# A change to a kernel

A Trainium2 kernel in Tile. Each change is traced through the code before it is run; then its result is given, and at the end why.

## The inputs

From the reference program:

~~~python
D_MODEL = 1024
BATCH = 1
SEQ = 512
DEPTH = 2
CHUNK = 64
N_A_LAYERS = max(1, DEPTH // 2)
N_B_LAYERS = DEPTH - N_A_LAYERS
A_HEADS = 16
A_HEAD_DIM = D_MODEL // A_HEADS
A_LEFT_CHUNKS = 8
A_BAND = (A_LEFT_CHUNKS + 1) * CHUNK
A_MAX_REL = 2 * CHUNK
B_HEADS = 16
B_NOPE_DIM = 64
B_ROPE_DIM = 32
B_V_DIM = 64
B_Q_LORA = 384
B_KV_LORA = 256
ROPE_THETA = 10000.0
Q_BLOCK = 128
FFN_DIM = 2816
CONV_WIDTH = 3
NORM_EPS = 1e-6
NEG_INF = -1e30
DEPTH_2 = 1
EPS = 1e-6
DA_HEADS = 8
DA_HEAD_DIM = 64
DA_WIDTH = DA_HEADS * 2 * DA_HEAD_DIM
ML_HEADS = 4
ML_WIDTH = D_MODEL
ML_HEAD_DIM = ML_WIDTH // ML_HEADS
CONV_WIDTH_2 = 4
D_FF = 2816
FFN_RES = 0.5
N_MOD = 9
_drawn_inputs = setup_inputs
def setup_inputs(seed=0):
    out = dict(first_inputs(seed))
    for name, value in second_inputs(seed + 1).items():
        if name != "x":
            out[name + "_2"] = value
    return out
def setup_inputs(seed=0):
    import zlib
    import numpy as np
    out = dict(_drawn_inputs(seed))
    spreads = {}
    factors = {'norm1_g': 8.0,
     'norm2_g': 5.805,
     'kv_mod_b': 8.0,
     'kv_norm_g': 8.0,
     'b_kv_lat_norm_g': 8.0,
     'b_q_norm_g': 8.0,
     'f_conv_b': 6.303,
     'final_g': 2.865,
     'lambda_q1_2': 45.939,
     'lambda_k1_2': 64.0,
     'lambda_q2_2': 14.592,
     'g_subln_2': 50.846,
     'conv_b_2': 8.0,
     'ml_skip_2': 95.714,
     'g_mlnorm_2': 79.021,
     'g_ff2_2': 11.09,
     'g_ff1_2': 5.992}
    for name, (base, spread) in spreads.items():
        noise = np.random.default_rng([zlib.crc32(name.encode()), seed]).standard_normal(out[name].shape)
        drawn = base * np.exp(spread * noise) if base else spread * noise
        out[name] = __import__('jax').numpy.asarray(drawn.astype(out[name].dtype))
    for name, factor in factors.items():
        out[name] = (out[name] * factor).astype(out[name].dtype)
    return out
~~~

## The kernel

This version passes the check below. Parts that the changes do not touch are left out, as marked.

~~~python
import math
from contextlib import ExitStack
import numpy as np
import concourse.bass as bass
import concourse.tile as tile
from concourse import mybir
from concourse.masks import make_identity
from concourse._compat import with_exitstack
F32 = mybir.dt.float32
F32R = mybir.dt.float32r
I32 = mybir.dt.int32
AF = mybir.ActivationFunctionType
ALU = mybir.AluOpType
PSUM = bass.MemoryType.PSUM
T = 512
P = 128
# ... lines 17 to 19 left out
KF = 22
# ... lines 21 to 27 left out
_COLS = [
    ("mod_b0", 48), ("norm1_g0", 8), ("mod_b1", 48), ("kv_mod_b", 16), ("b_ada", 72),
    ("norm1_g1", 8), ("norm2_g0", 8), ("norm2_g1", 8),
# ... lines 31 to 42 left out
def _blocks(w):
    k, n = w.shape
    return np.ascontiguousarray(
        w.reshape(k // P, P, n // P, P).transpose(2, 1, 0, 3).reshape(n // P, P, k)
    )
def _group(b, g):
    n, p, k = b.shape
    return np.ascontiguousarray(b.reshape(n // g, g, p, k).transpose(0, 2, 1, 3).reshape(n // g, p, g * k))
def _slab(w, cols, kts):
    k, n = w.shape
    a = w.reshape(k // P // kts, kts, P, n // cols, cols).transpose(3, 0, 2, 1, 4)
    return np.ascontiguousarray(a.reshape(n // cols, k // P // kts, P, kts * cols))
def _tail(w):
    return _group(_blocks(w[-TAIL * P:]), 4)
def _rows(w, k0, k1, g):
    return _group(_blocks(w[k0 * P:k1 * P]), g)
# ... lines 59 to 63 left out
def _consts():
# ... lines 65 to 73 left out
    dcos = np.cos(ang.astype(np.float64)).astype(np.float32).T[freq]
    dsin = np.sin(ang.astype(np.float64)).astype(np.float32).T[freq] * sign[:, None]
    ropec = np.ascontiguousarray(np.stack([dcos, dsin]))
    t = np.arange(T)
    first = (t % CH) == 0
    scanm = np.ascontiguousarray(np.stack([
# ... lines 80 to 96 left out
    return dict(ropec=ropec, scanm=scanm, slr=np.ascontiguousarray(np.stack([sl, sr])),
                pl=np.ascontiguousarray(pl.reshape(4, 7 * P)), tri=np.ascontiguousarray(tri)), invf, dcm
def layout(i):
    i = {k: np.asarray(v) for k, v in i.items()}
    o, invf, dcm = _consts()
    o["x"] = np.ascontiguousarray(i["x"][0].T.reshape(KD, P, T))
    o["c"] = np.ascontiguousarray(np.concatenate([i["c"], i["c_2"]], 0))
    o["pos"] = np.ascontiguousarray(i["positions"].reshape(1, T))
    o["mod"] = np.ascontiguousarray(np.concatenate(
        [w.T.reshape(-1, P, D) for w in (i["mod_w"][0], i["mod_w"][1], i["kv_mod_w"], i["w_ada_2"][0])], 0))
    vec = {
        "mod_b0": i["mod_b"][0], "mod_b1": i["mod_b"][1], "kv_mod_b": i["kv_mod_b"], "b_ada": i["b_ada_2"][0],
        "norm1_g0": i["norm1_g"][0], "norm1_g1": i["norm1_g"][1], "norm2_g0": i["norm2_g"][0],
        "norm2_g1": i["norm2_g"][1], "kv_norm_g": i["kv_norm_g"], "lat_g": i["b_kv_lat_norm_g"],
# ... lines 111 to 115 left out
        "b_if": np.concatenate([i["b_if_2"][0], np.zeros(P - 8, np.float32)]), "dcm": dcm.T.reshape(-1),
    }
    o["par"] = np.ascontiguousarray(
        np.concatenate([vec[n].reshape(w, P).T for n, w in _COLS], 1).astype(np.float32))
    wqkv = i["a_wqkv"][0]
    bq, bk = _blocks(wqkv[:, :1024]), _blocks(wqkv[:, 1024:2048])
    o["wqk"] = np.ascontiguousarray(np.stack([bq, bk], 1).reshape(16, P, D))
    o["wv"] = np.ascontiguousarray(wqkv[:, 2048:].reshape(KD, P, 1024))
    rel = np.clip(np.arange(P)[:, None] - (np.arange(T)[None, :] - 384), -128, 128) + 128
    o["bias"] = np.ascontiguousarray(i["a_rel_bias"][0][:, rel])
    o["wo"], o["wot"] = _rows(i["a_wo"][0], 0, 6, 1), _tail(i["a_wo"][0])
    for l in range(2):
        o[f"fin{l}"] = _blocks(i["f_win"][l])
        _down(o, f"fout{l}", i["f_wout"][l])
    o["wdkv"] = _blocks(i["b_wdkv"])
# ... lines 131 to 137 stand in the diff
    for n in (1, 2):
        o[f"w{n}g"] = _blocks(i[f"w{n}_gate_2"][0])
        o[f"w{n}u"] = _blocks(i[f"w{n}_up_2"][0])
        _down(o, f"w{n}d", i[f"w{n}_down_2"][0])
    win = i["w_in_2"][0]
    perm = np.concatenate([np.r_[0:16, 32:48, 16:32, 48:64] + 64 * j for j in range(16)])
    dq, dk = _blocks(win[:, :1024][:, perm]), _blocks(win[:, 1024:2048][:, perm])
    o["dqk"] = np.ascontiguousarray(np.stack([dq, dk], 1).reshape(16, P, D))
    o["dv"] = _slab(win[:, 2048:3072], 256, 4)
    for j, n in enumerate(("wxm", "wop", "wga", "wgb")):
        o[n] = _blocks(win[:, 3072 + 1024 * j: 4096 + 1024 * j])
    for n in ("q", "k", "v"):
        w = i[f"w_m{n}_2"][0]
        o[f"wm{n}"] = np.ascontiguousarray(np.stack([_group(_blocks(w[h]), 2)[0] for h in range(4)]))
    wif = i["w_if_2"][0].reshape(3, 4, 2, P, 8).transpose(3, 0, 1, 2, 4)
    o["wif"] = np.ascontiguousarray(wif.reshape(P, 24, 8))
    o["wpa"] = _blocks(i["w_proj_a_2"][0])
    o["wpb"] = _blocks(i["w_proj_b_2"][0])
    o["wout"], o["woutt"] = _rows(i["w_out_2"][0], 0, 6, 1), _tail(i["w_out_2"][0])
    o["lam"] = np.ascontiguousarray(np.concatenate(
        [i[f"lambda_{n}_2"] for n in ("q1", "k1", "q2", "k2")], 0))
    return o
FULL = slice(0, T)
HALVES = (slice(0, T // 2), slice(T // 2, T))
class _Norm:
    def __init__(self, k, gs, sh):
        self.k, self.gs, self.sh = k, gs, sh
        self.accs = [k.tmp(tag="acc", bufs=3) for _ in range(2)]
        self.r, self.t = k.norm_tmps()
        self.u = [k.hl(k.gp, "u", 16) for _ in range(KD)]
    def stat(self, j, cs, fast=False):
# ... lines 169 to 188 left out
class _Norm2(_Norm):
    def __init__(self, k, g, gs, sh):
# ... lines 191 to 194 left out
        self.accs2 = [self.accs.pop(), k.tmp(tag="acc", bufs=3)]
        self.r1 = k.tmp(tag="rr", bufs=2)
# ... lines 197 to 205 left out
        ps = k.colsum([(a, k.epsones) for a in self.accs] + [(a, k.ones) for a in self.accs2], cs)
        k.rsqrt(self.r, ps, D, cs, self.t, eps=(k.eps2, EPS * EPS))
# ... lines 208 to 211 left out
        for cs in HALVES:
# ... lines 213 to 216 left out
class _NormOut(_Norm):
    def __init__(self, k, g):
        self.k, self.g = k, g
        self.accs = [k.tmp(tag="acc", bufs=3) for _ in range(2)]
# ... lines 221 to 227 left out
class _K:
# ... lines 229 to 232 left out
        self.gp = pool("gp")
        self.ps = pool("ps", space=PSUM)
# ... lines 235 to 238 left out
    def tmp(self, shape=(P, T), dt=F32, tag="tmp", bufs=6):
        return self.gp.tile(list(shape), dt, tag=tag, bufs=bufs, name=tag)
    def pg(self, n=T, tag="g"):
        return self.ps.tile([P, n], F32, tag=tag, bufs={"g": 3, "s": 2, "t": 2, "o": 1}[tag], name="ps_" + tag)
    def wload(self, ap, n=1024):
        nc = self.nc
        r = self.gp.tile([P, 1024], F32, tag="wr", bufs=4, name="wr")
        nc.sync.dma_start(r[:, :n], ap)
        h = self.gp.tile([P, 1024], F32R, tag="wh", bufs=3, name="wh")
        l = self.gp.tile([P, 1024], F32R, tag="wl", bufs=3, name="wl")
        nc.scalar.copy(h[:, :n], r[:, :n])
        nc.vector.tensor_tensor(l[:, :n], r[:, :n], h[:, :n].bitcast(F32), ALU.subtract)
        return h, l
    def mm3(self, ps, wh, wl, xh, xl, start, stop):
        mm = self.nc.tensor.matmul
        mm(ps, wh, xh, start=start, stop=False)
        mm(ps, wh, xl, start=False, stop=False)
        mm(ps, wl, xh, start=False, stop=stop)
    def gemm(self, w, acts, off=0, tag="g"):
        ps = self.pg(tag=tag)
        n = len(acts)
        for k, (xh, xl) in enumerate(acts):
            s = slice(off + k * P, off + k * P + P)
            self.mm3(ps, w[0][:, s], w[1][:, s], xh, xl, k == 0, k == n - 1)
        return ps
    def split(self, src, h, l):
        self.nc.scalar.copy(h, src)
        self.nc.vector.tensor_tensor(l, src, h.bitcast(F32), ALU.subtract)
    def hl(self, pool, tag, bufs, src=None):
        h = pool.tile([P, T], F32R, tag=tag, bufs=bufs, name=tag + "h")
        l = pool.tile([P, T], F32R, tag=tag, bufs=bufs, name=tag + "l")
        if src is not None:
            self.split(src, h, l)
        return h, l
    def run_bg(self, n):
        for _ in range(min(n, len(self.bg))):
            self.bg.pop(0)()
    def sq(self, acc, j, src, cs=FULL, scale=1.0, eng=None, first=False):
# ... lines 277 to 279 left out
        s = self.tmp(tag="sq", bufs=2)
        ins = nc.scalar.activation(s[:, cs], src[:, cs], AF.Square, scale=scale)
        (eng or nc.vector).tensor_tensor(acc[:, cs], acc[:, cs], s[:, cs], ALU.add)
        return ins
    def colsum(self, accs, cs=FULL, tag="s"):
        ps = self.pg(tag=tag)[:, :cs.stop - cs.start]
        for n, (acc, w) in enumerate(accs):
# ... lines 287 to 291 left out
    def rsqrt(self, r, ms, dim, cs, tmp, eps=None):
        nc = self.nc
        r, t = r[:, cs], tmp[:, cs]
# ... lines 295 to 298 left out
        nc.vector.scalar_tensor_tensor(t, ms, (eps[1] if eps else EPS) * dim, t, ALU.add, ALU.mult)
        nc.vector.scalar_tensor_tensor(r, t, 1.5, r, ALU.add, ALU.mult)
    def norm_tmps(self):
        return self.tmp(tag="rr", bufs=2), self.tmp(tag="nt", bufs=1)
    def norm_mod(self, src, r, gs, sh, h, l, cs=FULL, eng=None):
        nc = self.nc
        eng = eng or nc.vector
        t = self.tmp(tag="tn", bufs=2)[:, cs]
        nc.vector.scalar_tensor_tensor(t, src[:, cs], gs, r[:, cs], ALU.mult, ALU.mult)
        if sh is None:
            self.split(t, h[:, cs], l[:, cs])
        else:
            nc.scalar.activation(h[:, cs], t, AF.Identity, bias=sh)
            if eng is nc.gpsimd:
                nc.scalar.activation(t, t, AF.Identity, bias=sh)
                eng.tensor_tensor(l[:, cs], t, h[:, cs].bitcast(F32), ALU.subtract)
            else:
                eng.scalar_tensor_tensor(l[:, cs], t, sh, h[:, cs].bitcast(F32), ALU.add, ALU.subtract)
    def latent_norm(self, src, dim, g):
        acc = self.tmp(tag="acc", bufs=3)
        for j, t in enumerate(src):
            ins = self.sq(acc, j, t, first=j == 0)
            if j == 0:
                self.lnexp(ins)
        r, t = self.norm_tmps()
        self.rsqrt(r, self.colsum([(acc, self.ones)]), dim, FULL, t)
        out = []
        for j, t in enumerate(src):
            x = self.hl(self.gp, "u", 16)
# ... lines 328 to 340 stand in the diff
            for j in range(8):
                ps = self.pg(tag="gsgtgstg"[j])[:, :T // 2]
# ... lines 343 to 349 stand in the diff
            norm.apply(cs)
    def resid(self, j, ps, g, cs=FULL):
        self.nc.vector.scalar_tensor_tensor(self.h[j][:, cs], ps, g, self.h[j][:, cs], ALU.mult, ALU.add)
    def gemm_halves(self, ws, acts):
        pss = [self.pg() for _ in ws]
        for cs in HALVES:
            for w, ps in zip(ws, pss):
                for k, (xh, xl) in enumerate(acts):
                    s = slice(k * P, k * P + P)
                    self.mm3(ps[:, cs], w[0][:, s], w[1][:, s], xh[:, cs], xl[:, cs], k == 0, k == len(acts) - 1)
        return pss
    def gemv(self, j, cact, bias):
        nc = self.nc
        w = self.gp.tile([P, D], F32, tag="wr", bufs=4, name="wr")
        nc.sync.dma_start(w, self.a["mod"][j])
        nc.vector.tensor_tensor_reduce(w, w, cact, 1.0, 0.0, ALU.mult, ALU.add, accum_out=self.mods[:, j:j + 1])
        nc.vector.tensor_tensor(self.mods[:, j:j + 1], self.mods[:, j:j + 1], bias, ALU.add)
    def gain_scale(self, sc, g):
        nc = self.nc
        o = self.gp.tile([P, 8], F32, tag="gs", bufs=3, name="gs")
        nc.vector.scalar_tensor_tensor(o, sc, 1.0, g, ALU.add, ALU.mult)
        return o
    def softmax(self, pool, s, n, add, scale, pn):
# ... lines 373 to 375 left out
        nc.vector.tensor_tensor_reduce(p[:, :n], s[:, :n], add, -scale, BIG, ALU.add, ALU.min, accum_out=st[:, 0:1])
        nc.scalar.activation(p[:, :n], p[:, :n], AF.Exp, bias=st[:, 0:1], scale=-1.0, accum_out=st[:, 1:2])
        nc.vector.reciprocal(st[:, 2:3], st[:, 1:2])
        return p, st
    def head(self, pool, probs, v, m):
        nc = self.nc
        pth = pool.tile([P, 13, P], F32R, tag="pth", bufs=2, name="pth")
        ptl = pool.tile([P, 13, P], F32R, tag="ptl", bufs=2, name="ptl")
        for i in range(4):
            p = probs(i)
            t = self.pg(tag="t")
            for j in range(i + 1):
                nc.tensor.transpose(t[:, j * P:(j + 1) * P], p[:, j * P:(j + 1) * P], self.ident)
# ... lines 389 to 408 stand in the diff
        oo = []
        for p in range(8):
            if p < 7:
                t = self.tmp(tag="tn", bufs=2)
                self.nc.sync.dma_start(t, dram[p])
            else:
                t = self.o32
            oo.append(self.hl(self.gp, "u", 16, t))
        return oo
    def build(self):
        nc, a, gp = self.nc, self.a, self.gp
# ... lines 420 to 437 left out
        with self.tc.tile_pool(name="ca", bufs=1) as ca:
# ... lines 439 to 442 left out
            m0, m1 = (lambda j: self.mods[:, 8 * j:8 * j + 8]), (lambda j: self.mods[:, 48 + 8 * j:56 + 8 * j])
            mk, ada = (lambda j: self.mods[:, 96 + 8 * j:104 + 8 * j]), (lambda j: self.mods[:, 112 + 8 * j:120 + 8 * j])
            norm = self.block_a(cact, m0)
# ... lines 446 to 448 left out
            with self.tc.tile_pool(name="pr", bufs=1) as pr:
                self.rope_tables(pr)
                norm = self.conv_ffn(0, norm, m0(5), 4, lambda: self.norm_of("kv_norm_g", mk(1), mk(0)))
                cact = self.c_act(ca, 1)
                norm = self.mla(norm, m1)
            self.bg = self.gemv_jobs(cact, [(j, 112, "b_ada") for j in range(112, 184)])
            norm = self.conv_ffn(1, norm, m1(5), 4, lambda: _Norm2(
                self, self.col("final_g", 0, 8), self.gain_scale(ada(1), self.col("g_ff1", 0, 8)), ada(0)))
        norm = self.swiglu("1", norm, ada(2), lambda: self.norm_of("g_mix", ada(4), ada(3)))
        norm = self.mix(norm, ada)
        self.swiglu("2", norm, ada(8), lambda: _NormOut(self, self.col("g_final", 0, 8)))
    def c_act(self, ca, j):
        nc = self.nc
        row = self.gp.tile([P, 1024], F32, tag="wr", bufs=4, name="crow")[0:1]
# ... lines 463 to 465 left out
        for q in range(2):
            s = slice(q * 512, q * 512 + 512)
            ps = self.pg()
            nc.tensor.matmul(ps, self.ones[0:1, :], row[:, s], start=True, stop=True)
            nc.scalar.copy(c[:, s], ps)
# ... lines 471 to 473 left out
    def norm_of(self, g, sc, sh):
        return _Norm(self, self.gain_scale(sc, self.col(g, 0, 8)), sh)
    def dump(self, name, tiles):
        if self.dbg and name in self.dbg:
            for k, t in enumerate(tiles):
                self.nc.sync.dma_start(self.dbg[name][k], t)
    def block_a(self, cact, m0):
        nc, a, gp = self.nc, self.a, self.gp
        gs = gp.tile([P, 8], F32, tag="gs", bufs=3, name="gs")
        norm = _Norm(self, gs, m0(0))
        u = norm.u
        with self.tc.tile_pool(name="pa", bufs=1) as pa:
            v32 = pa.tile([P, 4, 1024], F32, tag="v32", name="v32")
            def modulation(k):
                for j in (8 + k, k):
                    self.gemv(j, cact, self.col("mod_b0", j))
                nc.vector.scalar_tensor_tensor(gs[:, k:k + 1], self.mods[:, 8 + k:9 + k], 1.0,
                                               self.col("norm1_g0", k), ALU.add, ALU.mult)
            for cs in HALVES:
# ... lines 493 to 497 left out
                if not cs.start:
                    modulation(0)
                    w = self.wload(a["wv"][0])
            nc.sync.dma_start(self.par[:, 56:], a["par"][:, 56:])
            banks = [self.pg(tag=c) for c in "gggsstto"]
            vps = [banks[2 * t:2 * t + 2] for t in range(4)]
            for k in range(KD):
                if k:
                    modulation(k)
                    w = self.wload(a["wv"][k])
                h, l = u[k]
                for q, cs in enumerate(HALVES):
                    norm.one(k, gs, cs)
                    for t in (2 * q, 2 * q + 1):
                        ts = slice(t * P, t * P + P)
                        for c in range(2):
                            ns = slice(c * 512, c * 512 + 512)
                            self.mm3(vps[t][c], h[:, ts], l[:, ts], w[0][:, ns], w[1][:, ns], k == 0, k == KD - 1)
            for t in range(4):
                for c in range(2):
                    cs = slice(c * 512, c * 512 + 512)
                    nc.scalar.copy(v32[:, t, cs], vps[t][c])
            self.bg = self.gemv_jobs(cact, [(j, 0, "mod_b0") for j in range(16, 40)])
            od = [self.dp.tile([P, T], F32, tag=f"oa{p}", name=f"oa{p}") for p in range(7)]
            def project(p):
                wq = self.wload(a["wqk"][2 * p])
                ps = self.gemm(wq, u)
                qh, ql = self.hl(pa, "q", 4)
                nc.scalar.activation(qh, ps, AF.Copy, scale=0.125)
                nc.vector.scalar_tensor_tensor(ql, ps, 0.125, qh.bitcast(F32), ALU.mult, ALU.subtract)
                wk = self.wload(a["wqk"][2 * p + 1])
                k = self.hl(pa, "k", 4, self.gemm(wk, u))
                return (qh, ql), k, self.vsplit(pa, v32[:, :, p * P:p * P + P])
            nxt = project(0)
            for p in range(8):
                (qh, ql), (kh, kl), v = nxt
                for e in range(2):
                    b = pa.tile([P, T], F32, tag="b", bufs=2, name="b")
                    nc.sync.dma_start(b, a["bias"][2 * p + e])
                    nc.gpsimd.memset(b[0:64, 448:512], NEG)
                    rs = slice(64 * e, 64 * e + 64)
                    def probs(i):
                        n = P * (i + 1)
                        s = self.pg(tag="s")
                        qs = slice(i * P, i * P + P)
                        self.mm3(s[:, :n], qh[rs, qs], ql[rs, qs], kh[rs, :n], kl[rs, :n], True, True)
                        pr, st = self.softmax(pa, s, n, b[:, 384 - P * i:512], 1.0, 4)
                        nc.vector.tensor_scalar(pr[:, :n], pr[:, :n], st[:, 2:3], None, ALU.mult)
                        return pr
                    self.pair_out(pa, od, p, self.head(pa, probs, [x[:, :, rs] for x in v], 64), e)
# ... lines 548 to 558 stand in the diff
            self.resid(j, self.gemm(x, oo[:6]), gate[:, j:j + 1])
        norm = mk_norm()
        self.tail(tw, oo[6:], gate, norm)
        return norm
    def conv_ffn(self, l, norm, gate, nbg, mk_norm):
        nc, a, gp = self.nc, self.a, self.gp
        u = norm.u
        cw = lambda tap, j: self.col(f"cw{l}", 44 * tap + j)
        def hidden(pf, f, hid):
            ws = [self.wload(a[f"fin{l}"][f + KF * half]) for half in range(2)]
            pss = self.gemm_halves(ws, u) if f == 0 else None
            y = []
            for half in range(2):
                j = f + KF * half
                ps = pss[half] if pss else self.gemm(ws[half], u)
                t = pf.tile([P, T], F32, tag="cv", bufs=6, name="cv")
                nc.scalar.activation(t, ps, AF.Identity, bias=self.col(f"cb{l}", j), scale=cw(2, j))
                nc.vector.scalar_tensor_tensor(t[:, 1:], ps[:, :T - 1], cw(1, j), t[:, 1:], ALU.mult, ALU.add)
                nc.vector.scalar_tensor_tensor(t[:, 2:], ps[:, :T - 2], cw(0, j), t[:, 2:], ALU.mult, ALU.add)
                y.append(t)
            nc.scalar.activation(y[0], y[0], AF.Silu)
            nc.vector.tensor_tensor(y[0], y[0], y[1], ALU.mult)
            hid.append(self.hl(pf, "hid", 24, y[0]))
            self.run_bg(nbg)
        norm = self.ffn(hidden, f"fout{l}", gate, mk_norm)
        self.dump(f"hf{l}", self.h)
        return norm
    def ffn(self, hidden, wd, gate, mk_norm):
        with self.tc.tile_pool(name="pf", bufs=1) as pf:
            for pi, (f0, f1) in enumerate(PARTS):
                hid = []
# ... lines 590 to 596 stand in the diff
                n, g = f1 - f0, 8 // (f1 - f0)
                for j in range(8):
                    if j % g == 0:
                        w = self.wload(self.a[f"{wd}{pi}"][j // g])
                    self.resid(j, self.gemm(w, hid, (j % g) * n * P), gate[:, j:j + 1])
            self.run_bg(1000)
# ... lines 603 to 609 stand in the diff
        t = pool.tile([P, T], F32, tag="rt", bufs=2, name="rt")
# ... lines 611 to 617 stand in the diff
        nc.gpsimd.memset(hpi, math.pi / 2)
        sgn = pr.tile([P, 1], F32, tag="sgn", name="sgn")
        nc.gpsimd.memset(sgn, 1.0)
        for g in range(4):
            nc.gpsimd.affine_select(sgn[32 * g:32 * g + 32], sgn[32 * g:32 * g + 32], pattern=[[0, 1]],
                                    compare_op=ALU.is_ge, fill=-1.0, base=-16, channel_multiplier=1)
        self.cos = pr.tile([P, T], F32, tag="cos", name="cos")
        self.sin = pr.tile([P, T], F32, tag="sin", name="sin")
        with self.tc.tile_pool(name="pq", bufs=1) as pool:
            pi32 = pool.tile([P, T], I32, tag="pos", name="pos")
            nc.sync.dma_start(pi32, a["pos"].to_broadcast([P, T]))
# ... lines 629 to 633 left out
            nc.vector.tensor_scalar(n, ang, 1.0 / (2 * math.pi), magic, ALU.mult, ALU.add)
            nc.vector.tensor_scalar(n, n, -magic, None, ALU.add)
# ... lines 636 to 638 left out
            for c in (c1, c2, c3):
                nc.vector.scalar_tensor_tensor(ang, n, -c, ang, ALU.mult, ALU.add)
            lim = float(np.nextafter(np.float32(math.pi), np.float32(0)))
            nc.vector.tensor_scalar(ang, ang, lim, -lim, ALU.min, ALU.max)
            nc.scalar.activation(n, ang, AF.Abs)
            nc.scalar.activation(self.cos, n, AF.Sin, bias=hpi, scale=-1.0)
            nc.scalar.activation(self.sin, ang, AF.Sin)
            nc.vector.tensor_scalar(self.sin, self.sin, sgn, None, ALU.mult)
    def mla(self, norm, m1):
        nc, a, gp = self.nc, self.a, self.gp
        with self.tc.tile_pool(name="pm", bufs=1) as pm:
            cos, sin = self.cos, self.sin
            u = norm.u
# ... lines 652 to 658 stand in the diff
            psk = self.gemm(w, u)
            gs1 = self.gain_scale(m1(1), self.col("norm1_g1", 0, 8))
# ... lines 661 to 685 stand in the diff
            ws, qrs = {}, {}
            def project(p):
# ... lines 688 to 721 stand in the diff
        nc, a, gp = self.nc, self.a, self.gp
        u = norm.u
        hg = gp.tile([P, 8], F32, tag="hg", bufs=2, name="hg")
        nc.vector.tensor_scalar(hg, gt, 0.5, None, ALU.mult)
        def hidden(pf, f, hid):
            if f == 1 and isinstance(norm, _Norm2):
                norm.finish()
            ws = [self.wload(a[f"w{n}{c}"][f]) for c in "gu"]
            pss = self.gemm_halves(ws, u) if f == 0 else [self.gemm(w, u) for w in ws]
            t = pf.tile([P, T], F32, tag="cv", bufs=4, name="cv")
            nc.scalar.activation(t, pss[0], AF.Silu)
            nc.vector.tensor_tensor(t, pss[1], t, ALU.mult)
            hid.append(self.hl(pf, "hid", 24, t))
        out = self.ffn(hidden, f"w{n}d", hg, mk_norm)
        self.dump(f"hs{n}", self.h)
        return out
    def mix(self, norm, ada):
        nc, a, gp = self.nc, self.a, self.gp
        u = norm.u
        with self.tc.tile_pool(name="px", bufs=1) as px:
# ... lines 742 to 748 stand in the diff
                    w = self.wload(a["wout"][j], 768)
                    self.resid(j, self.gemm(w, mm[:6]), gt[:, j:j + 1])
                norm = self.norm_of("g_ff2", ada(7), ada(6))
                self.tail(tw, mm[6:], gt, norm)
        self.dump("hx", self.h)
        return norm
    def mlstm(self, u, mg):
        nc, a, gp = self.nc, self.a, self.gp
        dram = {n: [self.dp.tile([P, T], F32, tag=f"{n}{j}", name=f"{n}{j}") for j in range(8)]
                for n in ("mv", "xc", "xs", "so", "sg", "y")}
        for n in ("mq", "mk"):
            dram[n] = [self.dp.tile([4, P, T], F32, tag=f"{n}{h}", name=f"{n}{h}") for h in range(4)]
        with self.tc.tile_pool(name="pl", bufs=1) as pl:
# ... lines 762 to 765 left out
            slr = [pl.tile([P, T], F32, tag="slr", bufs=2, name="slr") for _ in range(2)]
# ... lines 767 to 769 left out
            self.ml_prep(pl, u, dram, plc, slr, brow)
            self.ml_heads(pl, u, mg, dram, plc, tri, slr, brow)
    def ml_prep(self, pp, u, dram, plc, slr, b):
        nc, a = self.nc, self.a
        wr = self.gp.tile([P, 1024], F32, tag="wr", bufs=4, name="wif32")
# ... lines 775 to 779 left out
        nc.scalar.copy(wif, wif32)
        nc.vector.tensor_tensor(wif[:, :, 32:40], wif32[:, :, 32:40], wif[:, :, 0:8].bitcast(F32), ALU.subtract)
        big = lambda: pp.tile([P, T], F32, tag="stg", bufs=5, name="stg")
        gps = self.pg(tag="s")
        def conv(j):
            w = self.wload(a["wxm"][j])
            ps = self.gemm(w, u, tag="t")
            x = pp.tile([P, 4, T], F32R, tag="xs", bufs=4, name="xs")
            self.split(ps, x[:, 0], x[:, 1])
# ... lines 789 to 791 left out
            for d in range(1, 4):
                nc.vector.scalar_tensor_tensor(t[:, d:], ps[:, :T - d], cw(3 - d), t[:, d:], ALU.mult, ALU.add)
            nc.scalar.activation(t, t, AF.Silu)
            nc.sync.dma_start(dram["xc"][j], t)
            self.split(t, x[:, 2], x[:, 3])
            return [(x[:, q], x[:, q + 1]) for q in (0, 2)]
        def project(h, xs):
            for ni, n in enumerate("vqk"):
                w = self.wload(a[f"wm{n}"][h], 512)
                for e in range(2):
                    ps = self.gemm(w, [x[n != "v"] for x in xs], 256 * e)
                    if n == "v":
                        t = big()
                        nc.scalar.copy(t, ps)
                        nc.sync.dma_start(dram["mv"][2 * h + e], t)
                        x = self.hl(pp, "qk", 6, t)
                    else:
                        x = self.hl(pp, "qk", 6, ps)
                        for q in range(2):
                            nc.sync.dma_start(dram["m" + n][h][2 * q + e], x[q].bitcast(F32))
# ... lines 812 to 821 left out
        for j in range(8):
            if j == 4:
                spread()
            w = self.wload(a["wop"][j])
            t = big()
            nc.scalar.activation(t, self.gemm(w, u), AF.Sigmoid)
            nc.sync.dma_start(dram["so"][j], t)
            x = big()
            nc.sync.dma_start(x, dram["xc"][j])
            nc.vector.scalar_tensor_tensor(x, x, self.col("ml_skip", j), t, ALU.mult, ALU.mult)
            nc.sync.dma_start(dram["xs"][j], x)
    def ml_gates(self, pp, gps, plc, slr, b):
        nc, a = self.nc, self.a
        rows = [x[0:8, q] for x in [pp.tile([P, 4, T], F32, tag="xs", bufs=4, name="rows") for _ in range(2)]
# ... lines 836 to 838 left out
        nc.scalar.copy(gl, gps[32:40, :])
        gt = row("gt")
        nc.vector.scalar_tensor_tensor(gt, gps[0:8, :], self.col("b_if")[0:8], gl, ALU.add, ALU.add)
# ... lines 842 to 852 left out
        nc.vector.scalar_tensor_tensor(fg, fg, 0.0, e1, ALU.min, ALU.subtract)
        nc.vector.tensor_tensor_scan(b, sm0, fg, 0.0, ALU.mult, ALU.add)
        nc.vector.tensor_tensor(ig, ig, b, ALU.subtract)
        cm = row("cm")[0:4]
        nc.vector.tensor_tensor_scan(cm, sm1, ig, NEG, ALU.add, ALU.max)
# ... lines 858 to 862 left out
        nc.vector.tensor_tensor_scan(sml[:, 17:25], sml[:, 0:8], sml[:, 8:16], 0.0, ALU.max, ALU.add)
        c3 = lambda t: t.rearrange("p (c k) -> p c k", k=CH)
        nc.vector.tensor_tensor(c3(cm), c3(cm), sml[:, 16:24].unsqueeze(2).to_broadcast([4, 8, CH]), ALU.max)
        nc.vector.scalar_tensor_tensor(b, b, -1.0, cm, ALU.mult, ALU.subtract)
        nc.vector.tensor_scalar(cm, cm, -1.0, None, ALU.mult)
        def spread():
            psd = self.pg(tag="t")
# ... lines 870 to 883 left out
    def ml_heads(self, pl, u, mg, dram, plc, tri, slr, b):
        nc, a, gp = self.nc, self.a, self.gp
# ... lines 886 to 897 left out
        def scores(h):
            ksl, qsl = back4("mk", h), back4("mq", h)
            x = pl.tile([P, 4, T], F32R, tag="xs", bufs=4, name="sw").rearrange("p a t -> p (a t)")
            x2 = pl.tile([P, T], F32R, tag="qk", bufs=6, name="sw2")
# ... lines 902 to 904 left out
            for j in range(4):
# ... lines 906 to 913 left out
                nc.vector.tensor_tensor(ar[:, :P], ar[:, :P], tri, ALU.add)
# ... lines 915 to 917 left out
                self.split(wt[:, :n], *sw[j])
            return sw
        def values(h):
            v32 = [back("mv", 2 * h + e) for e in range(2)]
            vt = []
            for tp in range(2):
                ps = self.pg(tag="s")
                for t2 in range(2):
                    for e in range(2):
                        t = 2 * tp + t2
                        nc.tensor.transpose(ps[:, 256 * t2 + P * e:256 * t2 + P * e + P],
                                            v32[e][:, t * P:t * P + P], self.ident)
                vt.append(self.hl(pl, "qk", 6, ps))
            return vt
        def output(h, sw, vt):
            num = []
            for e in range(2):
                ps = self.pg()
                for j in range(4):
                    vs = slice(256 * (j % 2) + P * e, 256 * (j % 2) + P * e + P)
                    self.mm3(ps[:, P * j:], vt[j // 2][0][:, vs], vt[j // 2][1][:, vs], *sw[j], j == 0, j == 3)
                num.append(ps)
            den = self.pg(tag="o")
# ... lines 941 to 944 left out
        def normed(h, num, den):
            em = self.pg()
# ... lines 947 to 951 left out
            acc = self.tmp(tag="acc", bufs=3)
# ... lines 953 to 959 left out
            for e in range(2):
                j = 2 * h + e
                so, xs = back("so", j), back("xs", j)
                t = self.tmp(tag="tn", bufs=2)
                nc.vector.scalar_tensor_tensor(t, num[e], self.col("g_mlnorm", j), r, ALU.mult, ALU.mult)
                nc.vector.tensor_tensor(t, t, so, ALU.mult)
                nc.vector.tensor_tensor(t, t, xs, ALU.add)
                if h < 3:
                    nc.sync.dma_start(dram["y"][j], t)
                y.append(t)
            return y
        def gate(j):
            w = self.wload(a["wgb"][j])
            t = pl.tile([P, T], F32, tag="stg", bufs=5, name="sg")
            nc.scalar.copy(t, self.gemm(w, u))
            nc.sync.dma_start(dram["sg"][j], t)
        sw, vt = scores(0), values(0)
        for h in range(4):
            gate(2 * h)
            nxt = scores(h + 1) if h < 3 else None
            gate(2 * h + 1)
# ... lines 981 to 985 left out
        ybs = [self.hl(gp, "u", 16, back("y", j)) for j in range(6)] + [self.hl(gp, "u", 16, t) for t in y]
        for js in ((0, 1, 2), (3, 4, 5), (6, 7)):
            ws = [self.wload(a["wpb"][j]) for j in js]
            pss = [self.pg() for _ in js]
            for ks in ((0, 6), (6, 8)):
                for w, ps in zip(ws, pss):
                    for k in range(*ks):
                        s = slice(k * P, k * P + P)
                        self.mm3(ps, w[0][:, s], w[1][:, s], *ybs[k], k == 0, k == 7)
            for j, ps in zip(js, pss):
# ... lines 996 to 998 left out
                nc.vector.tensor_tensor(mg[j], mg[j], t, ALU.add)
    def diff(self, u, px):
        nc, a, gp = self.nc, self.a, self.gp
        ya = []
        y32 = [px.tile([P, T], F32, tag="mg", bufs=8, name="y") for _ in range(8)]
        with self.tc.tile_pool(name="pd", bufs=1) as pd:
            cos = pd.tile([P, T], F32, tag="cos", name="cos")
            sin = pd.tile([P, T], F32, tag="sin", name="sin")
            nc.sync.dma_start(cos, a["ropec"][0])
            nc.sync.dma_start(sin, a["ropec"][1])
            lv = pd.tile([P, 4, 64], F32, tag="lv", name="lv")
            for j in range(4):
                nc.sync.dma_start(lv[:, j], a["lam"][j:j + 1, :].to_broadcast([P, 64]))
            lc = pd.tile([P, 4], F32, tag="lc", name="lc")
            for j in range(2):
                nc.vector.tensor_tensor_reduce(lv[:, 2 * j], lv[:, 2 * j], lv[:, 2 * j + 1], 1.0, 0.0, ALU.mult,
                                               ALU.add, accum_out=lc[:, j:j + 1])
            nc.scalar.activation(lc[:, 0:2], lc[:, 0:2], AF.Exp)
            nc.vector.tensor_tensor(lc[:, 2:3], lc[:, 1:2], lc[:, 0:1], ALU.subtract)
            nc.vector.tensor_scalar(lc[:, 2:3], lc[:, 2:3], -0.2, None, ALU.add)
            gsub = pd.tile([P, 1], F32, tag="gsub", name="gsub")
            nc.vector.tensor_scalar(gsub, self.col("g_subln"), 0.8, None, ALU.mult)
            v32s = {}
            def project(hd):
                if hd % 2 == 0:
                    ws = [self.wload(a["dv"][hd // 2, kk]) for kk in range(2)]
                    v32 = v32s[hd // 2] = pd.tile([P, 4, 256], F32, tag="v32", bufs=1, name="v32")
                    for t in range(4):
                        ts = slice(t * P, t * P + P)
                        ps = self.pg()[:, :256]
                        for k in range(KD):
                            w, ks = ws[k // 4], slice((k % 4) * 256, (k % 4) * 256 + 256)
                            self.mm3(ps, u[k][0][:, ts], u[k][1][:, ts], w[0][:, ks], w[1][:, ks], k == 0, k == 7)
                        nc.scalar.copy(v32[:, t], ps)
                v = self.vsplit(pd, v32s[hd // 2][:, :, (hd % 2) * P:(hd % 2) * P + P])
# ... lines 1034 to 1042 stand in the diff
                (qh, ql), (kh, kl), v = nxt
                if hd < 7:
                    nxt = project(hd + 1)
                def probs(i):
                    n = P * (i + 1)
                    qs = slice(i * P, i * P + P)
                    pp = []
                    for c in range(2):
                        rs = slice(64 * c, 64 * c + 64)
                        s = self.pg(tag="s")
                        self.mm3(s[:, :n], qh[rs, qs], ql[rs, qs], kh[rs, :n], kl[rs, :n], True, True)
                        pp.append(self.softmax(pd, s, n, self.mask[:, 384 - P * i:512], 0.125, 4))
# ... lines 1055 to 1057 left out
                    nc.vector.scalar_tensor_tensor(p0[:, :n], p1[:, :n], s1[:, 3:4], p0[:, :n], ALU.mult, ALU.add)
                    return p0
                ops = self.head(pd, probs, v, P)
                nc.scalar.copy(y32[hd], ops)
                sq = pd.tile([P, T], F32, tag="hn", bufs=2, name="hs")
                nc.scalar.activation(sq, ops, AF.Square)
                r = pd.tile([P, T], F32, tag="hn", bufs=2, name="hr")
                self.rsqrt(r, self.colsum([(sq, self.ones)], tag="o"), 128, FULL, sq)
                nc.vector.scalar_tensor_tensor(y32[hd], y32[hd], gsub, r, ALU.mult, ALU.mult)
            ga = [self.gemm(self.wload(a["wga"][j]), u) for j in range(2)]
            slots = [("qk", 8)] * 6 + [("vs", 4)] * 4 + [("p", 4)] * 4 + [("rt", 2)] * 2
            yas = []
            for j, y in enumerate(y32):
                h, l = [pd.tile([P, T], F32R, tag=t, bufs=n, name="yh") for t, n in slots[2 * j:2 * j + 2]]
                self.split(y, h, l)
                yas.append((h, l))
            mg = []
            for j in range(8):
                t = pd.tile([P, T], F32, tag="hn", bufs=2, name="sg")
                nc.scalar.activation(t, ga.pop(0), AF.Sigmoid)
                m = px.tile([P, T], F32, tag="mg", bufs=8, name="mg")
                nc.vector.tensor_tensor(m, self.gemm(self.wload(a["wpa"][j]), yas), t, ALU.mult)
                mg.append(m)
                if j < 6:
                    ga.append(self.gemm(self.wload(a["wga"][j + 2]), u))
# ... lines 1083 to 1086 left out
def kernel(**inputs):
# ... lines 1088 to 1100 left out
    return np.ascontiguousarray(np.asarray(y).reshape(D, T).T).reshape(1, T, D)
~~~

## The check

Each version is built for the chip and then run in the instruction-level simulator with its race detector on. The run must end, and the outputs must be finite and agree with the reference within bounds. A version can fail by a data race, a semaphore race, a deadlock, NaN or inf, wrong values, a read of memory that it has not written, or a refusal by the build. The simulator fills memory that was never written with NaN and refuses most reads of bytes that still belong to an earlier tile. Tile gives a tile its slot at its first write; tiles of one tag take their slots in the order in which the code first writes them, while other ready work may be reordered; a deadlock over slots is found when the kernel is built.

## Change 1, to the kernel above

~~~diff
--- before.py
+++ after.py
@@ -131,7 +131,7 @@
     o["wkr"] = _blocks(np.tile(i["b_wkr"], (1, 4)))
     o["wdq"] = _blocks(i["b_wdq"][0])
     o["wuk"] = _group(_blocks(i["b_wuk"]), 4)
-    o["wuv"] = _slab(i["b_wuv"], 512, 2)[:, 0]
+    o["wuv"] = _group(_blocks(i["b_wuv"]), 4)
     o["wuq"] = _group(_blocks(i["b_wuq"][0]), 2)
     o["wqr"] = _group(_blocks(i["b_wqr"][0]), 2)
     o["bwo"], o["bwot"] = _rows(i["b_wo"][0], 0, 6, 1), _tail(i["b_wo"][0])
@@ -328,13 +328,13 @@
             self.norm_mod(t, r, self.col(g, j), None, *x)
             out.append(x)
         return out
-    def tail_weights(self, pool, tag, wname):
+    def tail_weights(self, pool, tags, wname):
         nc = self.nc
-        w = pool.tile([P, 4, 1024], F32R, tag=tag, name="tw")
+        w = [pool.tile([P, 1024], F32R, tag=t, bufs=n, name="tw") for t, n in tags]
         for q in range(2):
             r = self.gp.tile([P, 1024], F32, tag="wr", bufs=4, name="wr")
             nc.sync.dma_start(r, self.a[wname][q])
-            self.split(r, w[:, q], w[:, 2 + q])
+            self.split(r, w[2 * q], w[2 * q + 1])
         return w
     def tail(self, tw, acts, gate, norm):
         for cs in HALVES:
@@ -343,7 +343,7 @@
                 q, off = j // 4, (j % 4) * TAIL * P
                 for k in range(TAIL):
                     s = slice(off + k * P, off + k * P + P)
-                    self.mm3(ps, tw[:, q, s], tw[:, 2 + q, s], acts[k][0][:, cs], acts[k][1][:, cs],
+                    self.mm3(ps, tw[2 * q][:, s], tw[2 * q + 1][:, s], acts[k][0][:, cs], acts[k][1][:, cs],
                              k == 0, k == TAIL - 1)
                 self.resid(j, ps, gate[:, j:j + 1], cs)
                 norm.stat(j, cs)
@@ -389,20 +389,41 @@
             sl = slice(i, 4 * i + 1, 3)
             self.split(t[:, :P * (i + 1)].rearrange("p (j q) -> p j q", q=P), pth[:, sl, :], ptl[:, sl, :])
         ps = self.pg(tag="o")
-        o = ps[:m, :]
         for j in range(4):
             f = lambda x: x[:, 4 * j:3 * j + 4, :].rearrange("p b q -> p (b q)")
-            self.mm3(o[:, j * P:], v[0][:, j], v[1][:, j], f(pth), f(ptl), j == 0, j == 3)
+            o = ps[:, j * P:]
+            if m == P:
+                self.mm3(o, v[0][:, j], v[1][:, j], f(pth), f(ptl), j == 0, j == 3)
+            elif len(v) == 2:
+                self.mm3(o[:m], v[0][:, j], v[1][:, j], f(pth), f(ptl), j == 0, j == 3)
+            else:
+                w = v[0][:, j]
+                nc.tensor.matmul(o, w.rearrange("p a d -> p (a d)"), f(pth), start=j == 0, stop=j == 3)
+                nc.tensor.matmul(o[:m], w[:, 0], f(ptl), start=False, stop=j == 3)
         return ps
+    def halves(self, ps, ts, both, low, q=None):
+        nc = self.nc
+        for e in range(2):
+            r, o = slice(64 * e, 64 * e + 64), slice(64 - 64 * e, 128 - 64 * e)
+            nc.scalar.copy(ts[e][r], ps[r])
+            if both:
+                nc.gpsimd.dma_start(ts[e][o], ts[e][r])
+            nc.vector.tensor_tensor(low[r] if both else ts[e][o], ps[r], ts[e][r].bitcast(F32), ALU.subtract)
     def vsplit(self, pool, src):
         h = pool.tile([P, 4, P], F32R, tag="vs", bufs=4, name="vsh")
         l = pool.tile([P, 4, P], F32R, tag="vs", bufs=4, name="vsl")
         self.split(src, h, l)
         return h, l
-    def pair_out(self, pool, dram, p, ps, e):
+    def pair_out(self, pool, dram, p, ps, e, lows=False):
         if e == 0:
             self.o32 = pool.tile([P, T], F32, tag="o", bufs=2, name="o")
-        self.nc.scalar.copy(self.o32[64 * e:64 * e + 64], ps[0:64, :])
+        o = self.o32[64 * e:64 * e + 64]
+        if lows:
+            t = self.tmp(tag="tn", bufs=2)[0:64]
+            self.nc.scalar.copy(t, ps[64:128, :])
+            self.nc.vector.tensor_tensor(o, ps[0:64, :], t, ALU.add)
+        else:
+            self.nc.scalar.copy(o, ps[0:64, :])
         if e == 1 and p < 7:
             self.nc.sync.dma_start(dram[p], self.o32)
     def pairs_back(self, dram):
@@ -548,11 +569,11 @@
                     if e == 0 and p < 7:
                         nxt = project(p + 1)
                 self.run_bg(3)
-            out = self.branch_out(pa, od, "wo", m0(2), lambda: self.norm_of("norm2_g0", m0(4), m0(3)))
+            out = self.branch_out(pa, [("pth", 2), ("ptl", 2)] * 2, od, "wo", m0(2), lambda: self.norm_of("norm2_g0", m0(4), m0(3)))
         self.dump("ha", self.h)
         return out
-    def branch_out(self, pool, od, w, gate, mk_norm):
-        tw = self.tail_weights(pool, "v32", w + "t")
+    def branch_out(self, pool, tags, od, w, gate, mk_norm):
+        tw = self.tail_weights(pool, tags, w + "t")
         oo = self.pairs_back(od)
         for j in range(8):
             x = self.wload(self.a[w][j], 768)
@@ -590,7 +611,7 @@
                 for f in range(f0, f1):
                     hidden(pf, f, hid)
                 if pi == 2:
-                    tw = self.tail_weights(pf, "tw", wd + "t")
+                    tw = self.tail_weights(pf, [("tw", 4)] * 4, wd + "t")
                     last = []
                     for f in range(f1, KF):
                         hidden(pf, f, last)
@@ -603,7 +624,7 @@
             norm = mk_norm()
             self.tail(tw, last, gate, norm)
         return norm
-    def rope(self, pool, ps, cos, sin, h, l):
+    def rope(self, pool, ps, cos, sin):
         nc = self.nc
         s = pool.tile([P, T], F32, tag="rt", bufs=2, name="rt")
         nc.vector.stream_shuffle(s, ps, [(j + 16) % 32 for j in range(32)])
@@ -611,7 +632,7 @@
         nc.vector.tensor_tensor(t, ps, cos, ALU.mult)
         nc.vector.tensor_tensor(s, s, sin, ALU.mult)
         nc.vector.tensor_tensor(t, t, s, ALU.add)
-        self.split(t, h, l)
+        return t
     def rope_tables(self, pr):
         nc, a = self.nc, self.a
         hpi = pr.tile([P, 1], F32, tag="hpi", name="hpi")
@@ -652,7 +673,7 @@
             ck32, cq32 = [], []
             ws = [self.wload(a["wdkv"][j]) for j in range(2)]
             for ps in self.gemm_halves(ws, u):
-                t = pm.tile([P, T], F32, tag="k", bufs=4, name="lat")
+                t = pm.tile([P, T], F32, tag="k", bufs=6, name="lat")
                 nc.scalar.copy(t, ps)
                 ck32.append(t)
             w = self.wload(a["wkr"][0])
@@ -661,25 +682,16 @@
             u1 = [self.hl(gp, "u", 16) for _ in range(KD)]
             for j in range(KD):
                 self.norm_mod(self.h[j], norm.r, gs1[:, j:j + 1], m1(0)[:, j:j + 1], *u1[j])
-            kr = self.hl(gp, "u", 16)
-            self.rope(pm, psk, cos, sin, *kr)
+            kr = gp.tile([P, T], F32R, tag="u", bufs=16, name="kr")
+            t = self.rope(pm, psk, cos, sin)
+            nc.scalar.copy(kr[0:96], t[0:96])
+            nc.vector.tensor_tensor(kr[64:96], t[64:96], kr[64:96].bitcast(F32), ALU.subtract)
             for j in range(3):
                 w = self.wload(a["wdq"][j])
                 t = pm.tile([P, T], F32, tag="q", bufs=4, name="lat")
                 nc.scalar.copy(t, self.gemm(w, u1))
                 cq32.append(t)
             ck = self.latent_norm(ck32, 256, "lat_g")
-            v32 = pm.tile([P, 4, 1024], F32, tag="v32", name="v32")
-            for c in range(2):
-                w = self.wload(a["wuv"][c])
-                for t in range(4):
-                    ts = slice(t * P, t * P + P)
-                    ps = self.pg()
-                    for k in range(2):
-                        ks = slice(k * 512, k * 512 + 512)
-                        self.mm3(ps, ck[k][0][:, ts], ck[k][1][:, ts], w[0][:, ks], w[1][:, ks], k == 0, k == 1)
-                    cs = slice(c * 512, c * 512 + 512)
-                    nc.scalar.copy(v32[:, t, cs], ps)
             cq = self.latent_norm(cq32, 384, "q_norm_g")
             scale = (64 + 32) ** -0.5
             od = [self.dp.tile([P, T], F32, tag=f"ob{p}", name=f"ob{p}") for p in range(7)]
@@ -688,34 +700,50 @@
                 if p % 4 == 0:
                     ws["uk"] = self.wload(a["wuk"][p // 4])
                     ws["qr"] = self.wload(a["wqr"][p // 4], 768)
+                    ws["uv"] = self.wload(a["wuv"][p // 4])
                 if p % 2 == 0:
                     ws["uq"] = self.wload(a["wuq"][p // 2], 768)
-                kn = self.hl(pm, "k", 4, self.gemm(ws["uk"], ck, 256 * (p % 4)))
-                qn = self.hl(pm, "q", 4, self.gemm(ws["uq"], cq, 384 * (p % 2)))
+                kn = [pm.tile([P, T], F32R, tag="k", bufs=6, name="kn") for _ in range(3)]
+                self.halves(self.gemm(ws["uk"], ck, 256 * (p % 4)), kn, True, kn[2])
+                qn = [pm.tile([P, T], F32R, tag="q", bufs=4, name="qn") for _ in range(2)]
+                self.halves(self.gemm(ws["uq"], cq, 384 * (p % 2)), qn, False, None)
                 if p % 2 == 0:
-                    qrs[p // 2] = self.hl(gp, "u", 16)
-                    self.rope(pm, self.gemm(ws["qr"], cq, 384 * ((p // 2) % 2)), cos, sin, *qrs[p // 2])
-                return kn, qn, qrs[p // 2], self.vsplit(pm, v32[:, :, p * P:p * P + P])
+                    h, l = self.hl(gp, "u", 16, self.rope(pm, self.gemm(ws["qr"], cq, 384 * ((p // 2) % 2)), cos, sin))
+                    for g in range(4):
+                        qrs[g] = pm.tile([P, T], F32R, tag="qr", bufs=6, name="qr")
+                        for q, x in enumerate((h, l, h)):
+                            nc.gpsimd.dma_start(qrs[g][32 * q:32 * q + 32], x[32 * g:32 * g + 32])
+                ps = self.pg()
+                for t in range(4):
+                    ts = slice(t * P, t * P + P)
+                    for k in range(2):
+                        s = slice(256 * (p % 4) + k * P, 256 * (p % 4) + k * P + P)
+                        self.mm3(ps[:, ts], ck[k][0][:, ts], ck[k][1][:, ts], ws["uv"][0][:, s], ws["uv"][1][:, s],
+                                 k == 0, k == 1)
+                v = pm.tile([P, 4, 2, 2, 64], F32R, tag="vs", bufs=2, name="vs")
+                ps = ps.rearrange("p (j e d) -> p j e d", j=4, e=2)
+                nc.scalar.copy(v[:, :, :, 0], ps)
+                nc.vector.tensor_tensor(v[:, :, :, 1], ps, v[:, :, :, 0].bitcast(F32), ALU.subtract)
+                return kn, qn, [qrs[2 * (p % 2) + e] for e in range(2)], v
             nxt = project(0)
             for p in range(8):
                 kn, qn, qr, v = nxt
                 for e in range(2):
                     rs = slice(64 * e, 64 * e + 64)
-                    g = (2 * p + e) % 4
-                    rr = slice(32 * g, 32 * g + 32)
                     def probs(i):
                         n = P * (i + 1)
-                        s = self.pg(tag="s")
+                        s = self.pg(tag="s")[:, :n]
                         qs = slice(i * P, i * P + P)
-                        self.mm3(s[:, :n], qn[0][rs, qs], qn[1][rs, qs], kn[0][rs, :n], kn[1][rs, :n], True, False)
-                        self.mm3(s[:, :n], qr[0][rr, qs], qr[1][rr, qs], kr[0][rr, :n], kr[1][rr, :n], False, True)
+                        nc.tensor.matmul(s, qn[e][:, qs], kn[e][:, :n], start=True, stop=False)
+                        nc.tensor.matmul(s, qn[e][rs, qs], kn[2][rs, :n], start=False, stop=False)
+                        nc.tensor.matmul(s, qr[e][0:96, qs], kr[0:96, :n], start=False, stop=True)
                         pr, st = self.softmax(pm, s, n, self.mask[:, 384 - P * i:512], scale, 4)
                         nc.vector.tensor_scalar(pr[:, :n], pr[:, :n], st[:, 2:3], None, ALU.mult)
                         return pr
-                    self.pair_out(pm, od, p, self.head(pm, probs, [x[:, :, rs] for x in v], 64), e)
+                    self.pair_out(pm, od, p, self.head(pm, probs, [v[:, :, e]], 64), e, True)
                     if e == 0 and p < 7:
                         nxt = project(p + 1)
-            out = self.branch_out(pm, od, "bwo", m1(2), lambda: self.norm_of("norm2_g1", m1(4), m1(3)))
+            out = self.branch_out(pm, [("pth", 2), ("ptl", 2)] * 2, od, "bwo", m1(2), lambda: self.norm_of("norm2_g1", m1(4), m1(3)))
         self.dump("hm", self.h)
         return out
     def swiglu(self, n, norm, gt, mk_norm):
@@ -742,7 +770,7 @@
             mg = self.diff(u, px)
             self.mlstm(u, mg)
             with self.tc.tile_pool(name="pt", bufs=1) as pt:
-                tw = self.tail_weights(pt, "tw", "woutt")
+                tw = self.tail_weights(pt, [("tw", 4)] * 4, "woutt")
                 mm = [self.hl(gp, "u", 16, mg[k]) for k in range(8)]
                 gt = ada(5)
                 for j in range(8):
@@ -1034,9 +1062,7 @@
                 qk = []
                 for q in range(2):
                     w = self.wload(a["dqk"][2 * hd + q])
-                    x = self.hl(pd, "qk", 8)
-                    self.rope(pd, self.gemm(w, u), cos, sin, *x)
-                    qk.append(x)
+                    qk.append(self.hl(pd, "qk", 8, self.rope(pd, self.gemm(w, u), cos, sin)))
                 return (*qk, v)
             nxt = project(0)
             for hd in range(8):
~~~

### Trace

1. The hunks, in order.
- `wuv`: layout becomes `_group(_blocks(..), 4)`, shape [2, 128, 1024].
- `tail_weights`: four [128, 1024] F32R tiles with tags passed in, in place of one [128, 4, 1024].
- `tail`: indexes `tw[2q]`, `tw[2q+1]`.
- `head`: three branches; the new one issues two matmuls per `j` into PSUM tag "o".
- `halves` (new): ScalarE copy, GpSimd SBUF-to-SBUF DMA, VectorE subtract on 64-partition halves.
- `pair_out`: `lows` adds `ps[64:128]` through a "tn" tile.
- `branch_out`: tail weights take tags "pth" and "ptl" (bufs 2).
- `ffn`, `mix`: tail weights take "tw", bufs 4.
- `rope`: returns `t`; callers split.
- `mla`: "k" bufs 4 to 6; `kr` is one "u" tile; `v32` and its two `wuv` loads removed; `ws["uv"]` loaded in `project`; new tag "qr" (bufs 6); "vs" [128,4,2,2,64], bufs 2; three score matmuls.
- `diff`: `hl(pd, "qk", 8, rope(..))`.

2. Tail weights. `split(r, w[2q], w[2q+1])` writes high then low, and `tail` reads them as `wh`, `wl`. With `[("pth", 2), ("ptl", 2)] * 2` each tag gets two tiles of 4096 B per partition, below the 13·128·4 = 6656 B slot. The last readers of the earlier "pth"/"ptl" tiles are the final `head` matmuls, which need nothing from the tail, so both slots come free. "tw" is 4 × 4096 B, the same 16 KiB as before.

3. Weight slots in `project`. `wload` allocates `h` with `tag="wh", bufs=3` and `l` with `tag="wl", bufs=3`. Earlier "wh" tiles (`wkr`, `wdq`) are all consumed before `project(0)`. The passing code, by trip:
- p=0: `uk0`, `qr0`, `uq0`, three slots.
- p=2: `uq1` takes the slot of `uq0`, last read at p=1.
- p=4: `uk1`, `qr1`, `uq2` follow `qr0` (last read p=2), `uk0` and `uq1` (last read p=3).
Three live tiles at most, equal to `bufs`.

The changed code at p=0 writes in order `ws["uk"]`, `ws["qr"]`, `ws["uv"]`, `ws["uq"]`. Tiles of one tag are first written in code order, so `uk0`, `qr0`, `uv0` hold the three slots and `nc.scalar.copy(h[:, :n], r[:, :n])` for `uq0` needs one of them released.

4. Can any of the three be released without `uq0`? Their last readers:
- `uk0`: `self.gemm(ws["uk"], ck, 256 * (p % 4))` at p=3.
- `qr0`: `self.gemm(ws["qr"], cq, 384 * ((p // 2) % 2))` at p=2.
- `uv0`: `mm3(ps[:, ts], .., ws["uv"][0][:, s], ..)` at p=3, and already at p=0.
Each of those writes a fresh PSUM tile of tag "g" (`gemm` defaults to `tag="g"`, `self.pg()` too). The "g" tiles of `project(0)` are first written in the order: `uk` gemm, `uq` gemm, `qr` gemm, `v` tile. The second one is first written by `mm(ps, wh, xh, start=start, ..)` with `wh = ws["uq"][0]`. Every later "g" tile, those of p=2 and p=3 included, stands behind it. The cycle: `uq0`'s copy waits for a "wh" slot; a slot waits for the last read of `uk0`, `qr0` or `uv0`; those reads wait behind the `uq` gemm's first write; that write waits for `uq0`. "wl" is short by the same count, four tiles on three slots.

5. A second path to the same cycle, independent of the "g" order, for `uk0`: `kn` takes three "k" tiles per trip with bufs 6, so p=2 needs the tiles of p=0 released. Their readers are `nc.tensor.matmul(s, qn[e][:, qs], kn[e][:, :n], ..)`, which need `qn`, hence `uq0`. For `qr0`: p=0 takes four "qr" slots of six and its readers also need `qn`. No schedule breaks the cycle of step 4, and a deadlock over slots is found at build.

6. The `wuv` layout. A block holds `w[k*128+p, n*128+c]` at `[n][p, k*128+c]`; grouping by 4 puts block `p % 4` at column `256*(p%4)`. For p=5, k=1 the slice is 384:512 of `wuv[1]`, rows 128:256 and columns 640:768 of the weight. That matches `ck[1]`. Each `t` opens with `start=True` in one bank; the Trainium skill, "PSUM — Partial Sum Buffer", says such a start clears the bank's written-bits and leaves the data, and group `t-1` is complete by then, so no partial sum is lost.

7. `halves` and the scores. With `both`, `kn[e][r]` is the high part, `kn[e][o]` a DMA copy of it, `kn[2][r]` the low part; e=0 and e=1 together fill all three tiles. Without it, `qn[e][r]` is high and `qn[e][o]` low. Matmul one gives qh·kh + ql·kh over 128 rows, matmul two qh·kl on `rs`. The DMA has an F32R destination; the Trainium skill, "DMA: Bandwidth & Descriptors", says that this always casts and that casting is for GpSimd only, and the line is `nc.gpsimd.dma_start`. The subtract has one PSUM and one SBUF input. For e=1 the three matmuls use rows 0:128, 64:128 and 0:96 into one bank; whether these count as conflicting row tiles across different sizes, the Trainium skill does not say, so that point stays open.

8. Rope parts. `wkr` is tiled four times, so each 32-row group of `t` is the same; `kr` becomes high, high, low on 0:32, 32:64, 64:96. `qrs[g]` becomes `(h, l, h)` on the same rows. Both are read as `[0:96]` only, all written. "qr" at p=2 needs eight tiles against six slots, but `qrs[0]`, `qrs[1]` are last read at p=0, ahead of `project(2)`. Index `2 * (p % 2) + e` equals the old `g`.

9. `head` and `pair_out`. `v[:, :, e][:, j]` is [128, 2, 64]; flattened it puts vh·ph on partitions 0:64 and vl·ph on 64:128. At j=0 `start=True` writes 128 partitions by 512 columns; later matmuls add. The second matmul adds vh·pl on 0:64. `pair_out` copies `ps[64:128]` to `t[0:64]` and adds `ps[0:64]`, one PSUM input. The sum has all three terms. How the builder treats two `stop=True` at j=3 is not in the printed lines.

10. Space in `pm`, per partition: `v32` −16384 B, "k" +4096 B, "qr" +12288 B, "vs" 2 × 4096 against 4 × 2048 B. The net is 0 B.

11. `rope` in `diff`: `t` ("rt") is read by `split` inside `hl` before the next `rope` call takes two more "rt" tiles; the arithmetic is unchanged.

12. Weighing. Layout, operands, values and space close in steps 2, 6 and 8 to 11. The row-tile question of step 7 is only possible and would show in the run, after the build. The slot cycle of steps 3 and 4 is certain on every schedule: four weights live on three "wh"/"wl" slots at `project(0)` in `mla`. The forecast is a deadlock over slots, reported when the kernel is built.

Verdict before the run: it deadlocks (chance of passing: 4 in 100).

### Result

The version deadlocked.

~~~text
DeadlockException: Deadlock detected!
Tile wh_6556 (needed by I-6558, InstTensorCopy from kernel.py::249) is waiting for a slot of tag 'wh' (without tag= or offset=, a tile's tag is its name) of pool 'gp' (bufs=3); all of that tag's slots are held by wh_6538, wh_6544, wh_6550.
Tile wr_7429 (needed by I-7430, InstDMACopy from kernel.py::246) is waiting for a slot of tag 'wr' (without tag= or offset=, a tile's tag is its name) of pool 'gp' (bufs=4); all of that tag's slots are held by wr_6554, wr_6947, wr_7417, wr_7423.
If the tiles on a line above must be live at the same time, raise bufs= for their tag or give some of them another tag.
[cut]
~~~

## Why change 1 failed

Another version passed the same check. Against the failing version (the hunks that bear on the fault; one other is left out):

~~~diff
--- before.py
+++ after.py
@@ -130,10 +130,9 @@
     o["wdkv"] = _blocks(i["b_wdkv"])
     o["wkr"] = _blocks(np.tile(i["b_wkr"], (1, 4)))
     o["wdq"] = _blocks(i["b_wdq"][0])
-    o["wuk"] = _group(_blocks(i["b_wuk"]), 4)
-    o["wuv"] = _group(_blocks(i["b_wuv"]), 4)
-    o["wuq"] = _group(_blocks(i["b_wuq"][0]), 2)
-    o["wqr"] = _group(_blocks(i["b_wqr"][0]), 2)
+    o["wp"] = np.ascontiguousarray(np.concatenate(
+        [_blocks(i["b_wuk"]), _blocks(i["b_wuv"]), _blocks(i["b_wuq"][0])], 2))
+    o["wqr"] = _blocks(i["b_wqr"][0])
     o["bwo"], o["bwot"] = _rows(i["b_wo"][0], 0, 6, 1), _tail(i["b_wo"][0])
     for n in (1, 2):
         o[f"w{n}g"] = _blocks(i[f"w{n}_gate_2"][0])
@@ -695,20 +695,15 @@
             cq = self.latent_norm(cq32, 384, "q_norm_g")
             scale = (64 + 32) ** -0.5
             od = [self.dp.tile([P, T], F32, tag=f"ob{p}", name=f"ob{p}") for p in range(7)]
-            ws, qrs = {}, {}
+            qrs = {}
             def project(p):
-                if p % 4 == 0:
-                    ws["uk"] = self.wload(a["wuk"][p // 4])
-                    ws["qr"] = self.wload(a["wqr"][p // 4], 768)
-                    ws["uv"] = self.wload(a["wuv"][p // 4])
+                w = self.wload(a["wp"][p], 896)
+                kn = [pm.tile([P, T], F32R, tag="k", bufs=6, name="kn") for _ in range(3)]
+                self.halves(self.gemm(w, ck), kn, True, kn[2])
+                qn = [pm.tile([P, T], F32R, tag="q", bufs=4, name="qn") for _ in range(2)]
+                self.halves(self.gemm(w, cq, 512), qn, False, None)
                 if p % 2 == 0:
-                    ws["uq"] = self.wload(a["wuq"][p // 2], 768)
-                kn = [pm.tile([P, T], F32R, tag="k", bufs=6, name="kn") for _ in range(3)]
-                self.halves(self.gemm(ws["uk"], ck, 256 * (p % 4)), kn, True, kn[2])
-                qn = [pm.tile([P, T], F32R, tag="q", bufs=4, name="qn") for _ in range(2)]
-                self.halves(self.gemm(ws["uq"], cq, 384 * (p % 2)), qn, False, None)
-                if p % 2 == 0:
-                    h, l = self.hl(gp, "u", 16, self.rope(pm, self.gemm(ws["qr"], cq, 384 * ((p // 2) % 2)), cos, sin))
+                    h, l = self.hl(gp, "u", 16, self.rope(pm, self.gemm(self.wload(a["wqr"][p // 2], 384), cq), cos, sin))
                     for g in range(4):
                         qrs[g] = pm.tile([P, T], F32R, tag="qr", bufs=6, name="qr")
                         for q, x in enumerate((h, l, h)):
@@ -717,9 +712,8 @@
                 for t in range(4):
                     ts = slice(t * P, t * P + P)
                     for k in range(2):
-                        s = slice(256 * (p % 4) + k * P, 256 * (p % 4) + k * P + P)
-                        self.mm3(ps[:, ts], ck[k][0][:, ts], ck[k][1][:, ts], ws["uv"][0][:, s], ws["uv"][1][:, s],
-                                 k == 0, k == 1)
+                        s = slice(256 + k * P, 384 + k * P)
+                        self.mm3(ps[:, ts], ck[k][0][:, ts], ck[k][1][:, ts], w[0][:, s], w[1][:, s], k == 0, k == 1)
                 v = pm.tile([P, 4, 2, 2, 64], F32R, tag="vs", bufs=2, name="vs")
                 ps = ps.rearrange("p (j e d) -> p j e d", j=4, e=2)
                 nc.scalar.copy(v[:, :, :, 0], ps)
~~~

The message names a `wh` tile waiting for a slot of pool `gp` (bufs=3), all three slots held. It does not name the weights; by the code they are likely `uk`, `qr` and `uv` of `project(0)` in `mla`, with `uq` waiting.

The rule comes from the message and the code: tiles of one tag that must be live together cannot exceed `bufs`. The passing kernel held three weights there, because `wuv` was consumed into `v32` before `project` began. The change adds `ws["uv"]`, so `ws["uq"]` is the fourth. `uk` and `uv` are last read at p=3, `qr` at p=2. Those reads write PSUM tiles of tag "g", which are first written in code order, behind the tile of `self.gemm(ws["uq"], cq, ..)` at p=0. That gemm needs the fourth weight, so no slot is released. The `wr` line follows: wr_6554, likely the source of the blocked copy, and three later loads hold all four slots.

The repair cures it. `o["wp"]` packs 256 + 256 + 384 = 896 columns per `p`, `w = self.wload(a["wp"][p], 896)` is read only within `project(p)`, and `wqr` is loaded per use with 384 columns. One call needs at most two `wh` tiles, and none is read by a later call.

On a chip. The build stops while the instructions are being ordered, so no program exists and nothing reaches a chip.

The trace in hindsight. Steps 3 and 4 decided it, by counting four weights against `bufs=3` and tracing the last reads; the count holds. Step 5's counts hold (nine `kn` tiles and eight "qr" tiles by p=2, against six slots each), but its claim of a path independent of the "g" order is false. A weight is released by its last gemm, which writes a "g" tile and needs no "k" or "qr" slot. Without that order, the `uk` gemms of p=2 and p=3 would fit in two of the three "g" slots, and the `qr` gemm of p=2 in one. The order of first writes in step 4 is what closes the cycle.

Step 7's doubt over rows 0:128, 64:128 and 0:96 in one bank: the printed hunks of the passing version do not touch those three matmuls, but one hunk is left out; if they are kept, the pass settles the simulator only. Step 9's doubt over two `stop=True` at j=3 is not run, since the build stopped first; the trace named no second fault beyond these doubts.

To carry over. When a change adds a tile to a shared tag inside a loop that keeps tiles across trips, list every tile of that tag with its last reader and compare the number live at once with `bufs`. If it is over, check whether any of those last readers can run before the waiting tile is written.
